# A change to a kernel

A Trainium2 kernel in raw Bass. Each change is traced through the code before it is run; then its result is given, and at the end why.

## The inputs

From the reference program:

~~~python
D_MODEL = 1024
BATCH = 1
SEQ = 1024
DEPTH = 1
GLA_HEADS = 4
GLA_DV = D_MODEL // GLA_HEADS
GLA_DK = GLA_DV // 2
GLA_RANK = 16
GLA_TAU = 16.0
GLA_CHUNK = 64
SWA_HD = 64
SWA_HEADS = D_MODEL // SWA_HD
SWA_KV_HEADS = 2
SWA_WINDOW = 128
ROPE_DIM = SWA_HD // 4
ROPE_THETA = 500000.0
D_FF = 2816
CONV_W = 3
N_BRANCH = 2
LN_EPS = 1e-5
RMS_EPS = 1e-6
ALPHA = (2.0 * DEPTH) ** 0.25
BETA = (8.0 * DEPTH) ** -0.25
N_MOD = 6
SPLITS = (
    GLA_HEADS * GLA_DK,
    GLA_HEADS * GLA_DK,
    GLA_HEADS * GLA_DV,
    GLA_HEADS * GLA_DV,
    GLA_RANK,
    SWA_HEADS * SWA_HD,
    SWA_KV_HEADS * SWA_HD,
    SWA_KV_HEADS * SWA_HD,
    N_BRANCH * D_MODEL,
)
D_IN = sum(SPLITS)
SPLIT_POINTS = tuple(int(v) for v in np.cumsum(SPLITS)[:-1])
_first_inputs = first_inputs
_narrow_inputs = first_inputs
DEPTH_2 = 2
GRID_W = 64
CTX_LEN = 256
N_EVEN = (DEPTH_2 + 1) // 2
N_ODD = DEPTH_2 // 2
NORM_EPS = 1e-6
ROPE_BASE = 10000.0
RET_HEADS = 8
RET_HD = 64
RWKV_HEADS = 8
def setup_inputs(seed=0):
    out = dict(first_inputs(seed))
    for name, value in second_inputs(seed + 1).items():
        if name != "x":
            out[name + "_2"] = value
    return out
def setup_inputs(seed=0):
    import zlib
    import numpy as np
    out = dict(_drawn_inputs(seed))
    spreads = {}
    factors = {}
    for name, (base, spread) in spreads.items():
        noise = np.random.default_rng([zlib.crc32(name.encode()), seed]).standard_normal(out[name].shape)
        drawn = base * np.exp(spread * noise) if base else spread * noise
        out[name] = __import__('jax').numpy.asarray(drawn.astype(out[name].dtype))
    for name, factor in factors.items():
        out[name] = (out[name] * factor).astype(out[name].dtype)
    return out
~~~

## The kernel

This version passes the check below. Parts that the changes do not touch are left out, as marked.

~~~python
import math
from collections import namedtuple
from contextlib import ExitStack, contextmanager
import numpy as np
import concourse.bass as bass
from concourse import mybir
F32 = mybir.dt.float32
I32 = mybir.dt.int32
U32 = mybir.dt.uint32
F32R = mybir.dt.float32r
ALU = mybir.AluOpType
ACT = mybir.ActivationFunctionType
AX_X = mybir.AxisListType.X
P = 128
D = 1024
KC = D // P
SEQ = 1024
# ... lines 18 to 20 left out
ALL = CTX + SEQ
# ... lines 22 to 25 left out
DMA = 16
@contextmanager
def stage(nc, name, *signals):
    sems = {s: nc.alloc_semaphore(f"{name}_{s}") for s in signals}
    with ExitStack() as mem:
        def sb(label, shape, dt=F32):
            return mem.enter_context(nc.sbuf_tensor(f"{name}_{label}", shape, dt))
        def ps(label, shape=(P, 512), dt=F32):
            return mem.enter_context(nc.psum_tensor(f"{name}_{label}", list(shape), dt))
        with nc.Block() as block:
            yield block, namedtuple("Signals", signals)(**sems), sb, ps
    nc.clear_and_free_semaphores(list(sems.values()))
    nc.all_engine_barrier()
# ... lines 39 to 49 left out
def gemm_units(s, sb, ps, hi, lo, w, strips, plan):
# ... lines 51 to 64 left out
    def load(eng, c):
# ... lines 66 to 124 left out
GH, GDK, GDV, CH = 4, 128, 256, 64
# ... lines 126 to 128 left out
def project_stage(nc, name, ident, parts, w, tiles, kinds, hi=None, lo=None, gates=None, alpha=1.0, affine=None, norm="rms", final=None):
# ... lines 130 to 135 left out
    with stage(nc, name, "const", "cols", "w0", "w1", "w2", "w3", "w_hi", "w_lo", "x_even", "x_odd", "silu", "gated", "turned", "y_hi", "y_lo", "mm", "r_out", "res_even", "res_odd", "var", "std", "normed", "root", "xn", "back", "h", "h_hi", "h_lo", "kept_even", "kept_odd") as (block, s, sb, ps):
# ... lines 137 to 174 left out
        def _(sp):
# ... lines 176 to 194 left out
            load_x(0)
            for k in range(KC):
# ... lines 197 to 203 stand in the diff
            load_res(1)
            in_order(step)
        @block.gpsimd
        def _(pool):
# ... lines 208 to 215 left out
            for m, k in enumerate(kinds):
                pool.dma_start(gate_rows[:, m], k.gate.partition_broadcast(P)).then_inc(s.const, DMA)
                for c, v in enumerate((k.scale, k.shift, k.weight)):
                    if v is not None:
                        pool.dma_start(cols[:, m, c, :], col_view(v), allow_slow_non_contiguous=True).then_inc(s.const, DMA)
            if affine:
                pool.dma_start(g_row[:], affine[0].partition_broadcast(P)).then_inc(s.const, DMA)
                pool.dma_start(b_row[:], affine[1].partition_broadcast(P)).then_inc(s.const, DMA)
            if final is not None:
                pool.dma_start(f_row[:], final.partition_broadcast(P)).then_inc(s.const, DMA)
# ... lines 226 to 230 left out
        def _(pe):
            def step(what, t):
                if what == "turn":
                    if gates:
                        pe.wait_ge(s.gated, t + 1)
# ... lines 236 to 266 left out
        def _(act):
# ... lines 268 to 274 left out
            def step(what, t):
# ... lines 276 to 297 left out
                if what == "h" and hi is not None:
# ... lines 299 to 304 left out
                    for k in range(KC):
                        act.activation(h[:, k, :], pb[k // 4][:, (k % 4) * P:(k % 4 + 1) * P], ACT.Identity,
                                       scale=cols[:, m, 0, k:k + 1], bias=cols[:, m, 1, k:k + 1])
# ... lines 308 to 315 left out
        def _(dve):
            def gated(t):
# ... lines 318 to 345 left out
            def step(what, t):
# ... lines 347 to 379 left out
                if what == "last":
                    dve.wait_ge(s.std, (t + 1) * n_norms)
# ... lines 382 to 399 left out
            gated(0)
            gated(1)
# ... lines 402 to 409 left out
def gla_stage(nc, ident, P1, w_lr, b_lr, norm_g, t_prefix, t_suffix, t_causal, YB, Y1):
    PERIOD = (("mask", 0), ("state_a", 0), ("gsum", 1), ("turn_q", 1), ("turn_k", 1), ("dmid", 1), ("exp", 1), ("attend", 0), ("kv_b", 0),
              ("mid", 1), ("gates", 0), ("silu", 1), ("ops", 1), ("kmid", 1), ("scores", 1), ("state_b", 0), ("square", 0), ("var", 0),
              ("kv_a", 1), ("y", 0), ("out", 0), ("load", 3))
    def in_order(part):
        for t in range(-1, NT):
            for what, later in PERIOD:
                if 0 <= t + later < NT:
# ... lines 418 to 424 stand in the diff
        yb = sb("yb", [P, 2, D])
        lr = sb("lr", [P, NT, 16])
# ... lines 427 to 445 left out
        S = sb("S", [P, 3, GH, GDV])
        sq = sb("sq", [P, GDV])
# ... lines 448 to 456 left out
        def _(sp):
            def part(what, t):
                if what != "load":
                    return
                if t >= 3:
                    sp.wait_ge(s.kv, 2 * (t - 3) + 2)
                    sp.wait_ge(s.gated, t - 2)
                sp.dma_start(x_all[:, t % 3], P1[t * P:(t + 1) * P, 0:C_LR]).then_inc((s.x0, s.x1, s.x2)[t % 3], DMA)
# ... lines 465 to 469 left out
            part("load", 0)
            sp.dma_start(causal[:], t_causal).then_inc(s.const, DMA)
            for h in range(GH):
                sp.dma_start(g_row[:, h, :], norm_g.partition_broadcast(P)).then_inc(s.const, DMA)
            part("load", 1)
            in_order(part)
        @block.gpsimd
        def _(pool):
            def load(t):
                par, tile = t % 2, slice(t * P, (t + 1) * P)
                if t >= 2:
                    pool.wait_ge(s.e_gate, t - 1)
                pool.dma_start(ga[:, par], P1[tile, C_GA:C_GB]).then_inc((s.ga_even, s.ga_odd)[par], DMA)
                pool.dma_start(gb[:, par], P1[tile, C_GB:C_GB + D]).then_inc((s.gb_even, s.gb_odd)[par], DMA)
                pool.dma_start(yb[:, par], YB[tile, :]).then_inc((s.gb_even, s.gb_odd)[par], DMA)
# ... lines 485 to 498 stand in the diff
            load(1)
            in_order(part)
            pool.wait_ge(s.stored_even, NT // 2 * DMA)
            pool.wait_ge(s.stored_odd, NT // 2 * DMA)
        @block.tensor
        def _(pe):
            def part(what, t):
# ... lines 506 to 540 left out
                if what in ("kv_a", "kv_b"):
                    half = slice(0, CH) if what == "kv_a" else slice(CH, P)
# ... lines 543 to 574 left out
            def part(what, t):
                par = t % 2
                if what == "exp":
                    act.wait_ge(s.gcum, t + 1)
                    if t >= 2:
                        act.wait_ge(s.state, 2 * t - 2)
                    act.activation(e_cum[:, par], bank[1][:], ACT.Exp).then_inc(s.cum_out, 1)
                    act.wait_ge(s.gsuf, t + 1)
                    if t:
                        act.wait_ge(s.ops, t)
                    act.activation(e_suf[:], bank[0][:], ACT.Exp).then_inc(s.e_cum, 1)
                if what == "mid":
                    act.wait_ge(s.dmid, t + 1)
                    if t:
                        act.wait_ge(s.kmid, t)
                    act.activation(e_up[:], dmid[:], ACT.Exp)
                    act.activation(e_dn[:], dmid[:], ACT.Exp, scale=-1.0).then_inc(s.e_mid, 1)
                if what == "silu":
                    x_in(act, t)
                    if t >= 2:
                        act.wait_ge(s.y, t - 1)
                    act.activation(eg[:, par, 0], x_all[:, t % 3, C_R:C_R + D], ACT.Silu)
                    act.wait_ge((s.ga_even, s.ga_odd)[par], (t // 2 + 1) * DMA)
                    act.activation(eg[:, par, 1], ga[:, par], ACT.Sigmoid).then_inc(s.e_gate, 1)
                    act.wait_ge((s.gb_even, s.gb_odd)[par], (t // 2 + 1) * (2 * DMA))
                    act.activation(gb[:, par], gb[:, par], ACT.Sigmoid).then_inc(s.b_gate, 1)
                if what == "square":
                    act.wait_ge(s.o_done, t + 1)
                    if t:
                        act.wait_ge(s.y, t)
                    for h in range(GH):
                        act.activation(sq[:], head(6, h), ACT.Square, accum_out=ss[:, h:h + 1])
                        act.drain()
                    act.sem_inc(s.sq, 1)
                    act.wait_ge(s.var, t + 1)
                    act.activation(rs[:], ss[:], ACT.Sqrt).then_inc(s.std, 1)
# ... lines 611 to 627 left out
        def _(dve):
            scale = float(GDK) ** -0.5
            def part(what, t):
# ... lines 631 to 637 left out
                if what == "ops":
# ... lines 639 to 649 left out
                    dve.scalar_tensor_tensor(qmid[:], bank[2][:], scale, e_up[:], ALU.mult, ALU.mult)
# ... lines 651 to 669 left out
                if what == "gates":
                    dve.wait_ge(s.e_gate, t + 1)
# ... lines 672 to 677 stand in the diff
                if what == "y":
                    dve.wait_ge(s.std, t + 1)
                    dve.reciprocal(rs[:], rs[:])
                    dve.drain()
                    if t >= 2:
                        dve.wait_ge((s.stored_even, s.stored_odd)[par], t // 2 * DMA)
# ... lines 684 to 689 stand in the diff
            dve.sem_inc(s.init, 1)
            dve.memset(S[:, 0], 0.0)
# ... lines 692 to 700 left out
ROPE_F = 8
# ... lines 702 to 739 left out
def in_stage(nc, ident, t_eye, padded, src, w_first, b_first, w_in, P1, pos, sinks, t_mask, t_first, t_freq, YB, conds, mods):
    with stage(nc, "g_in", "id_in", "zero", "pad_out", "c_in", "c_silu", "f0", "f1", "f2", "f3", "f4", "f5", "f6", "f7", "bias_T", "row_mm", "rows", "cond", "silu", "rows_in", "cols_T", "cols", "in_even", "in_odd", "var", "std", "xn", "in_T", "h", "h_hi", "h_lo",
# ... lines 742 to 761 left out
        rope = sb("rope", [P, 4, 18, ROPE_F])
# ... lines 763 to 1300 left out
def down_stage(nc, ident, fT, w, x_in, ctx, X2, gate, affine, kinds, hi, lo):
    blocks = len(PASSES) * FC
    after = blocks + 2
# ... lines 1304 to 1329 left out
        for what, lag in lags:
# ... lines 1331 to 1333 left out
    with stage(nc, "down", "const", "cols", "raw_even", "raw_odd", "f_hi", "w_hi", "f_lo", "w_lo", "mm", "evac", "x_even", "x_odd", "var", "std",
# ... lines 1335 to 1363 left out
        def _(sp):
            def load(b):
# ... lines 1366 to 1429 left out
        def _(act):
# ... lines 1431 to 1440 left out
            def piece(what, n):
# ... lines 1442 to 1446 left out
                if what == "back":
# ... lines 1448 to 1452 left out
                    for k in range(KC):
                        act.activation(h[:, k, :], pt[k // 4][:, (k % 4) * P:(k % 4 + 1) * P], ACT.Identity,
                                       scale=cols[:, m, 0, k:k + 1], bias=cols[:, m, 1, k:k + 1])
# ... lines 1456 to 1540 left out
U_RQ, U_RV, U_RZ, U_WZ, U_SHIFT, SHIFT_W, EVEN_IN = 0, 1024, 1536, 2048, 2560, 1792, 4352
HN, HD = 8, 64
# ... lines 1543 to 1610 left out
def retention_tables():
# ... lines 1612 to 1615 left out
    rope = np.zeros((ALL, 2, 32), np.float32)
    rope[:CTX, 0] = 1.0
    rope[CTX:, 0], rope[CTX:, 1] = np.cos(ang), np.sin(ang)
    sk, tq = np.arange(P)[:, None], np.arange(P)[None, :]
    dist = np.stack([np.maximum(tq - sk, 0), tq >= sk, np.maximum(sk - tq, 0), sk >= tq], 1).astype(np.float32)
# ... lines 1621 to 1623 left out
    return rope.reshape(ALL, 64), dist, q_pos, k_pos
def retention_stage(nc, ident, U2, decay, t_rope, t_dist, t_qpos, t_kpos, YB2):
    FIRST = (("rotate", 1), ("turn", 1), ("copy", 1), ("kd", 1), ("kv", 1), ("score", 1), ("keep", 1), ("silu", 1), ("am", 0), ("forward", 0), ("load", 5))
    SECOND = (("backward", 2), ("place", 2), ("qd", 2), ("out", 1), ("square", 0), ("var", 0), ("root", 0), ("y", 0), ("store", 0))
    def in_order(part):
        for t in range(-1, NTA):
# ... lines 1630 to 1635 left out
            if t == 4:
                part("q_exp", 0)
        for n in range(-2, NTA):
# ... lines 1639 to 1645 stand in the diff
        v = sb("v", [P, NTA, 512])
        z = sb("z", [P, NTA, 512])
        am = sb("am", [P, NTA, 2, 4, P])
# ... lines 1649 to 1655 left out
        dist = sb("dist", [P, 4, P])
        qpos = sb("qpos", [P, 2, P])
        kpos = sb("kpos", [P, 2])
        lg_all = sb("lg_all", [P, 2, HN])
        lg_half = sb("lg_half", [P, 2, 4])
        kdec = sb("kdec", [P, 2, HN, 1])
        gch = sb("gch", [P, 2, 4, 1])
# ... lines 1663 to 1668 left out
        sq = sb("sq", [P, HN, HD])
# ... lines 1670 to 1677 left out
        qk_in = (s.qk0, s.qk1, s.qk2, s.qk3)
        v_in = (s.v0, s.v1, s.v2, s.v3, s.v4)
        @block.sync
        def _(sp):
            def part(what, t):
                if what == "load":
                    if t >= 4:
                        sp.wait_ge(s.turned, t - 3)
                        sp.wait_ge(s.k_dec, t - 3)
                    sp.dma_start(qk[:, t % 4], U2[t * P:(t + 1) * P, 0:1024]).then_inc(qk_in[t % 4], DMA)
                if what == "store":
# ... lines 1689 to 1704 stand in the diff
            in_order(part)
            sp.wait_ge(s.stored_even, NTA // 2 * DMA)
            sp.wait_ge(s.stored_odd, NTA // 2 * DMA)
        @block.gpsimd
        def _(pool):
            def follow(to, of, d):
                pool.tensor_tensor(carry[:], kv[:, of, d], gch[:, d].broadcast_to([P, 4, HD]), ALU.mult)
                pool.drain()
# ... lines 1713 to 1718 stand in the diff
                if what == "backward" and 0 < t < NTA - 1:
                    follow(BWD_ORDER[t], BWD_ORDER[t - 1], 1)
                if what == "place":
                    u, par = BWD_ORDER[t], t % 2
                    if t >= 2:
                        pool.wait_ge(s.y_done, t - 1)
                    for a in range(2):
                        e = slice(a * HD, (a + 1) * HD)
                        if u:
                            pool.tensor_copy(st[e, par, 0, :, e], kv[e, u - 1, 0])
                        if t:
                            pool.tensor_copy(st[e, par, 1, :, e], kv[e, BWD_ORDER[t - 1], 1])
# ... lines 1731 to 1737 stand in the diff
            in_order(part)
        @block.tensor
        def _(pe):
            def part(what, t):
                if what == "turn":
# ... lines 1743 to 1745 left out
                    if t:
                        pe.wait_ge(s.qk, t)
                    for half, dst in ((0, pq), (512, pk)):
                        for b in range(4):
                            op = pe.transpose(dst[:, b, :], qk[:, t % 4, half + b * P:half + (b + 1) * P], ident[:])
# ... lines 1751 to 1760 left out
                if what == "score":
                    pe.wait_ge(s.qk, t + 1)
                    if t:
                        pe.wait_ge(s.am, t)
                    for h in range(HN):
                        half = slice(h % 2 * HD, (h % 2 + 1) * HD)
                        op = pe.matmul(pa[h % 2][:, h // 2, :], kT[half, t % 2, h // 2, :], qT[half, t, h // 2, :], start=True, stop=True)
                    op.then_inc(s.scores, 1)
                if what == "out":
# ... lines 1770 to 1782 left out
                    op.then_inc(s.y_done, 1)
            in_order(part)
        @block.scalar
        def _(act):
            def part(what, t):
                if what == "copy":
                    act.wait_ge(s.turned, t + 1)
                    if t >= 2:
                        act.wait_ge(s.scores, t - 1)
                    act.activation(qT[:, t], pq[:], ACT.Copy)
                    act.activation(kT[:, t % 2], pk[:], ACT.Copy).then_inc(s.qk, 1)
                if what == "keep":
                    act.wait_ge(s.kv, t + 1)
                    for d in range(2):
                        for a in range(2):
                            e = slice(a * HD, (a + 1) * HD)
                            op = act.activation(kv[e, t, d], pkv[d][e, :, e], ACT.Copy)
# ... lines 1800 to 1805 stand in the diff
                    act.drain()
                    act.sem_inc(s.dmat, 1)
                if what == "q_exp":
                    for d in range(2):
                        for b in range(4):
                            act.activation(qdec[:, d, b, :], qpos[:, d, :], ACT.Exp, scale=lg_half[:, d, b:b + 1])
                    act.drain()
                    act.sem_inc(s.q_exp, 1)
                if what == "silu" and t == NTA - 1:
                    act.wait_ge(s.z_in, DMA)
                    for n in range(NTA // 2):
                        op = act.activation(z[:, 2 * n:2 * n + 2], z[:, 2 * n:2 * n + 2], ACT.Silu)
                    op.then_inc(s.silu, 1)
                if what == "square":
                    act.wait_ge(s.y_done, t + 1)
                    if t:
                        act.wait_ge(s.y, t)
                    for h in range(HN):
                        act.activation(sq[:, h], po[t % 3][:, h // 2, h % 2 * HD:(h % 2 + 1) * HD], ACT.Square, accum_out=ss[:, h:h + 1])
                    act.drain()
                    act.sem_inc(s.sq, 1)
# ... lines 1827 to 1835 stand in the diff
            in_order(part)
        @block.vector
        def _(dve):
            def part(what, t):
                if what == "rotate":
                    dve.wait_ge(qk_in[t % 4], (t // 4 + 1) * DMA)
                    if t == NTC:
                        dve.wait_ge(s.rope, DMA)
                    heads = qk[:, t % 4].rearrange("p (h d) -> p h d", d=HD)
# ... lines 1845 to 1861 left out
                if what == "dist_mask":
                    dve.wait_ge(s.dmat, 1)
# ... lines 1864 to 1913 left out
def rwkv_prep_stage(nc, ident, U2, U2q, w0, w2, a0, a2, kk_w, ka, rk_w, PC, PD, t_feats, t_decay, w1, b1, f1, w2h, b2, f2, w3, t_fwd, KS):
# ... lines 1915 to 1953 left out
        for what, n in order():
# ... lines 1955 to 1965 left out
    with stage(nc, "prep", "const", "rows_in", "x_even", "x_odd", "near_even", "near_odd", "mixed", "keyed", "root", "tanh", "turned", "tT",
# ... lines 1967 to 1975 left out
        sq = sb("sq", [P, HN, HD])
# ... lines 1977 to 1991 left out
        dec = ws[:, 5 * SEQ:6 * SEQ].rearrange("p (b c) -> p b c", b=2)
# ... lines 1993 to 2037 left out
            def part(what, t):
                if what == "front":
                    sp.dma_start(feats[0:33], t_feats).then_inc(s.f_const, DMA)
                    sp.dma_start(w1s[:], w1).then_inc(s.f_const, DMA)
                    load_near(0)
                    load_x(0)
                    load_dec(0)
                    load_dec(1)
                    load_near(1)
                    load_x(1)
                if what == "mix":
                    store_rv(t)
                    if t + 2 < NTA:
                        load_near(t + 2)
                if what == "scale" and t + 2 < NT:
                    load_dec(t + 2)
                if what == "scale" and t == NT - 1:
                    load_w(0)
                    load_w(1)
                if what == "dots" and t + 2 < NTA:
                    load_x(t + 2)
                if what == "spec_out" and t % 4 == 3 and t // 4 + 2 < FCH:
                    load_w(t // 4 + 2)
# ... lines 2061 to 2067 left out
            def part(what, t):
                par = t % 2
                if what == "dots":
                    pool.wait_ge(s.scaled_out, t + 1)
                    pool.wait_ge(s.k_done, t + 1)
                    tile, done = slice(t * P, (t + 1) * P), (s.stored_even, s.stored_odd)[par]
                    pool.dma_start(PC[tile, 1024:1536], okk[:, par]).then_inc(done, DMA)
                    pool.dma_start(PC[tile, 1536:], dots[:, par]).then_inc(done, DMA)
                    pool.dma_start(PD[:, tile, :].rearrange("d p n -> p d n"), od[:, par].rearrange("p d a n -> p d (a n)")).then_inc(done, DMA)
                if what == "spec_out":
                    pool.wait_ge(s.s_out, t + 1)
                    fr, o, n = t // 4, t // 2 % 2, t % 2
                    pool.dma_start(KS[o, fr * P:(fr + 1) * P, n * 2 * HYW:(n + 1) * 2 * HYW], so[:, par].rearrange("p a c -> p (a c)")).then_inc((s.ks_even, s.ks_odd)[par], DMA)
# ... lines 2081 to 2085 left out
        def _(pe):
            def part(what, t):
# ... lines 2088 to 2123 left out
                if what == "lora":
# ... lines 2125 to 2127 left out
                    for n, d in ((0, 0), (0, 1), (1, 0), (1, 1)):
                        half = slice(d * 64, (d + 1) * 64)
# ... lines 2130 to 2143 left out
            def part(what, t):
                par = t % 2
                if what == "sine":
                    act.wait_ge(s.arg, t + 1)
                    act.activation(hid, arg, ACT.Sin).then_inc(s.sine, 1)
                if what == "low":
                    act.wait_ge(s.mixed, t + 1)
                    if t:
                        act.wait_ge(s.turned, t)
                    act.activation(td[:, 0, :], x[:, par, 1536:1664], ACT.Tanh)
                    act.activation(td[:, 1, :], x[:, par, 1664:1792], ACT.Copy)
                    act.drain()
                    act.sem_inc(s.tanh, 1)
                    if t:
                        act.wait_ge(s.ring, 4 * t)
                    act.wait_ge(s.turned, t + 1)
                    act.activation(tT[:], pt, ACT.Copy).then_inc(s.tT, 1)
                if what == "norm":
                    act.wait_ge(s.keyed, t + 1)
                    for h in range(HN):
                        act.activation(sq[:, h], kk[:, h], ACT.Square, accum_out=ss[:, h])
                    act.drain()
                    act.activation(ss[:], ss[:], ACT.Sqrt).then_inc(s.root, 1)
                if what == "lora_out":
                    act.wait_ge(s.lora_b, t + 1)
                    act.activation(sg[:], sg[:], ACT.Sigmoid).then_inc(s.sig, 1)
                    act.drain()
                    if t >= 2:
                        act.wait_ge((s.stored_even, s.stored_odd)[par], t // 2 * (3 * DMA))
                    act.activation(od[:, par, :, 0], sg[:, 0], ACT.Copy, scale=-math.exp(-0.5)).then_inc(s.scaled_out, 1)
                if what == "spec_out":
                    act.wait_ge(s.s_mm, t + 1)
                    if t >= 2:
                        act.wait_ge(s.s_out, t - 1)
                    act.activation(odd[:, par], acc[:, 2 * par + 1], ACT.Copy).then_inc(s.odd_out, 1)
# ... lines 2179 to 2292 left out
        before = (j < t) if d == 0 else (j > t)
# ... lines 2294 to 2306 left out
def rwkv_stage(nc, ident, PC, PD, t_sums, t_ends, t_pairs, t_level, t_eye16, AD, TD, RW, U2, ln_w, ln_b, YB2):
# ... lines 2308 to 2311 left out
    halves = [slice(0, HD), slice(HD, P)]
# ... lines 2313 to 2315 left out
    for u in DONE[2:NTA - 2]:
        GATED.append(max(GATED[-1] + 1, last_unit[u] + 2))
# ... lines 2318 to 2326 stand in the diff
    LATER = ("y_end", "y_load_z", "y_center", "y_square", "y_bonus")
    sums_at = PERIOD.index(("T1_out", 0))
    ENDING = tuple(p for p in PERIOD[:sums_at] if p[0] not in LATER) + PERIOD[sums_at:sums_at + 1]
# ... lines 2330 to 2336 stand in the diff
        if count > 0:
            eng.wait_ge(sem, count)
# ... lines 2339 to 2348 left out
        for what, n in FINAL:
# ... lines 2350 to 2357 left out
    def half(image, g):
        return image.rearrange("(h g x) -> g h x", g=2, x=HALF_IMAGE)[g, :, 0:HD * HD].rearrange("h (p t) -> p h t", p=HD)
# ... lines 2360 to 2366 stand in the diff
        xd = sb("xd", [P, 2, 3, 512])
        sums = sb("sums", [P, 2, P])
# ... lines 2369 to 2389 left out
        X = sb("X", [P, HN, HD])
# ... lines 2391 to 2396 left out
        yx = sb("yx", [P, 2, 512])
        yo = sb("yo", [P, 512])
        yv = sb("yv", [P, HN, HD])
        yz = sb("yz", [P, 512])
        yw = sb("yw", [P, 2, 512])
        ydots = sb("ydots", [P, 2, HN, 1])
        ymeans = sb("ymeans", [P, 2, HN, 1])
        yvars = sb("yvars", [P, 2, HN, 1])
        by_head = lambda t: t.rearrange("p (h d) -> p h d", d=HD)
        own_in, own_z = {K8: s.y_in_8, K9: s.y_in_9}, {K8: s.y_in_z_8, K9: s.y_in_z_9}
        other_in = lambda n: xd[:, n - K8, 2] if n >= K8 else yo[:]
        v_in = lambda n: by_head(xd[:, n - K8, 0]) if n >= K8 else yv[:]
        z_in = lambda n: xd[:, n - K8, 1] if n >= K8 else yz[:]
# ... lines 2410 to 2418 left out
        def _(sp):
            sp.dma_start(sums[:], t_sums.rearrange("d p t -> p d t")).then_inc(s.summing, DMA)
            sp.dma_start(ends[:], t_ends.rearrange("d p n -> p d n")).then_inc(s.summing, DMA)
            def part(what, n, i, d):
                if what == "load_in":
# ... lines 2424 to 2434 left out
                    if n == 1:
                        sp.wait_ge(s.init, 1)
                        for k in range(2):
                            for c in range(2):
                                for g, rs in enumerate(halves):
                                    sp.dma_start(half(TD[c][k], g), T0[rs, k]).then_inc(s.zeroed, DMA)
                    if n == 2:
                        sp.dma_start(yw[:, 0], ln_w.partition_broadcast(P)).then_inc(s.y_const, DMA)
                        sp.dma_start(yw[:, 1], ln_b.partition_broadcast(P)).then_inc(s.y_const, DMA)
# ... lines 2444 to 2447 left out
                if what == "tri_out":
                    sp.wait_ge(s.a_out, n * HN + HN)
                    wait(sp, (s.dg_f, s.dg_b)[d], i * DMA)
                    for g, rs in enumerate(halves):
                        sp.dma_start(half(AD[d], g), A[rs, n % 4, :, 0, rs]).then_inc((s.a_st_f, s.a_st_b)[d], DMA)
# ... lines 2453 to 2465 left out
                if what == "inv_in":
# ... lines 2467 to 2469 left out
                    for k, dst in enumerate((T0, TT0)):
                        for g, rs in enumerate(halves):
                            sp.dma_start(dst[rs, d], half(TD[d][k], g)).then_inc((s.t_in_f, s.t_in_b)[d], DMA)
                if what == "y_load":
                    tile = slice(i * P, (i + 1) * P)
                    if n >= 2:
                        sp.wait_ge((s.y_stored_even, s.y_stored_odd)[n % 2], n // 2 * DMA)
                    if n >= K8:
                        sp.wait_ge(s.ew, UNITS)
# ... lines 2479 to 2489 stand in the diff
                        sp.wait_ge(s.ew, UNITS)
                        sp.wait_ge(s.gsum, 2 * UNITS)
                        sp.wait_ge(s.y_bonus, n - 1)
                    else:
                        wait(sp, s.y_done, n)
                    for dst, src in ((v_in(n).rearrange("p h d -> p (h d)"), PC[tile, 512:1024]), (ydots[:, d, :, 0], PC[tile, 1536:1536 + HN]), (z_in(n), U2[tile, U_WZ:U_SHIFT])):
                        sp.dma_start(dst, src).then_inc(own_z[n] if n >= K8 else s.y_in_z, DMA)
            in_order(part)
        @block.gpsimd
        def _(pool):
# ... lines 2500 to 2502 left out
            def part(what, n, i, d):
                if what == "gain" and n >= 2:
                    pool.wait_ge(s.exps, 2 * n + 2)
                    wait(pool, s.mc, n - 3)
                    pool.tensor_tensor(gain[:, n % 4], ecol[:, (n - 2) % 4, :, 0], ecol[:, n % 4, :, 1], ALU.mult)
                    pool.drain()
                    pool.sem_inc(s.gain, 1)
# ... lines 2510 to 2527 stand in the diff
            in_order(part)
            pool.wait_ge(s.stored_f, NTA * DMA)
            pool.wait_ge(s.stored_b, NTA * DMA)
            pool.wait_ge(s.y_stored_even, NTA // 2 * DMA)
            pool.wait_ge(s.y_stored_odd, NTA // 2 * DMA)
        @block.tensor
        def _(pe):
            pe.wait_ge(s.summing, 2 * DMA)
            def part(what, n, i, d):
# ... lines 2537 to 2547 left out
                if what in ("turn0", "turn1"):
                    first, turned = (0, s.turned0) if what == "turn0" else (2, s.turned1)
                    pe.wait_ge(s.ew, n + 1)
                    pe.wait_ge(s.exps, 2 * n + 2)
# ... lines 2552 to 2644 left out
        def _(act):
            act.wait_ge(s.init, 1)
            def part(what, n, i, d):
# ... lines 2648 to 2693 left out
                if what == "T2_out":
# ... lines 2695 to 2699 left out
                if what == "u_out":
                    act.wait_ge(s.u_mm, n + 1)
                    act.activation(U[:], ru[:], ACT.Copy).then_inc(s.u_out, 1)
                if what == "out_out":
                    act.wait_ge(s.o_mm, n + 1)
                    if n:
                        act.wait_ge((s.stored_f, s.stored_b)[1 - d], ((n - 1) // 2 + 1) * DMA)
# ... lines 2707 to 2713 stand in the diff
                    else:
                        act.wait_ge(s.y_in_z, (n + 1) * (3 * DMA))
                    act.activation(z_in(n), z_in(n), ACT.Silu).then_inc(s.y_silu, 1)
                if what == "y_root":
                    act.wait_ge(s.y_var, n + 1)
                    act.activation(yvars[:, d], yvars[:, d], ACT.Sqrt).then_inc(s.y_std, 1)
            in_order(part)
        @block.vector
        def _(dve):
# ... lines 2723 to 2728 left out
            def substitute(d, first, last):
                tri, got = dg[:, d], inv[:, d, 0]
                for m in range(first, last):
                    j = m if d == 0 else BASE - 1 - m
                    ts, cs = (slice(j + 1, BASE), slice(0, j)) if d == 0 else (slice(0, j), slice(j + 1, BASE))
# ... lines 2734 to 2740 left out
            def part(what, n, i, d):
# ... lines 2742 to 2787 left out
                if what in ("X0_out", "X1_out"):
# ... lines 2789 to 2792 left out
                if what in ("T0_out", "T1_out"):
# ... lines 2794 to 2801 left out
                    dve.sem_inc(s.tt_out, 1)
                yn, ymean, yvar = yx[:, d], ymeans[:, d], yvars[:, d]
# ... lines 2804 to 2813 stand in the diff
                    dve.drain()
# ... lines 2815 to 2822 stand in the diff
                    dve.reciprocal(yvar, yvar)
                    dve.drain()
                    dve.tensor_tensor(yn.rearrange("p (h d) -> p h d", d=HD), yn.rearrange("p (h d) -> p h d", d=HD), yvar.broadcast_to([P, HN, HD]), ALU.mult)
# ... lines 2826 to 2832 stand in the diff
                    dve.drain()
                    dve.tensor_tensor(yn, yn, z_in(n), ALU.mult).then_inc(s.y_done, 1)
# ... lines 2835 to 2842 left out
def hyena_tables():
# ... lines 2844 to 2849 left out
    decay = np.exp(-t * deltas).astype(np.float32)
# ... lines 2851 to 2857 left out
    before, behind = np.ones((P, NT), np.float32), np.ones((P, NT), np.float32)
    before[0, 0] = 0.0
# ... lines 2860 to 3022 left out
FWD_BLOCKS, CONV_BLOCKS = 4 * FCH, 8 * FCH
TURN_FROM, PAIRS = 3, 9
INVERSE = [(q, h) for h in range(2) for q in range(3)] + [(q, h) for q in range(3, 8) for h in range(2)]
Block = namedtuple("Block", "order f n r q half t")
def hyena_na_stage(nc, ident, t_fwdb, t_inv, VX, KS, hy_bias, ZO, U3, KV3, BIAS, NA):
# ... lines 3028 to 3034 left out
    def block_at(c):
# ... lines 3036 to 3039 left out
        q, half = INVERSE[b - FWD_BLOCKS]
# ... lines 3041 to 3052 left out
    with stage(nc, "mix", "z_in", "z_hi", "z_lo", "w_0", "w_1", "w_2", "w_3", "conv_mm", "t_hi", "t_lo", "odd_out", "read", "ks_even", "ks_odd", "ks_read", "prod", "mixed", "b_row", "zb", "g_even", "g_odd",
# ... lines 3054 to 3174 left out
        def _(pool):
# ... lines 3176 to 3200 left out
            def store_rows(n):
                hp, half = divmod(n, 2)
# ... lines 3203 to 3510 left out
    rope, dist, q_pos, k_pos = retention_tables()
    sums, ends, pairs, level, eye16 = rwkv_tables()
    feats, decay, fwd, inv, fwdb = hyena_tables()
# ... lines 3514 to 3530 left out
    YB, Y1, X1, X2 = (scratch(n, SEQ, D) for n in ("YB", "Y1", "X1", "X2"))
    U2 = scratch("U2", ALL, EVEN_IN)
# ... lines 3533 to 3535 left out
    RW = scratch("RW", 2, ALL, 512)
# ... lines 3537 to 3594 left out
~~~

## The check

Each version is built for the chip and then run in the instruction-level simulator with its race detector on. The run must end, and the outputs must be finite and agree with the reference within bounds. A version can fail by a data race, a semaphore race, a deadlock, NaN or inf, wrong values, a read of memory that it has not written, or a refusal by the build. The simulator fills memory that was never written with NaN and refuses most reads of bytes that still belong to an earlier tile.

## Change 1, to the kernel above

~~~diff
--- before.py
+++ after.py
@@ -197,7 +197,7 @@
                 if k >= 4:
                     sp.wait_ge(s.w_lo, k - 3)
                 sp.dma_start(raw_of(k), w_v[:, k, :]).then_inc(w_in[k % 4], DMA)
-                if k == 3:
+                if k == 0:
                     load_x(1)
             sp.wait_ge(s.w_lo, KC)
             load_res(0)
@@ -418,7 +418,7 @@
                     part(what, t + later)
     with stage(nc, "gla", "const", "init", "lr_in", "w_in", "x0", "x1", "x2", "ga_even", "ga_odd", "gb_even", "gb_odd", "lrT", "lrT_c", "z",
                "ln", "g", "qT", "kT", "gcum", "cum_out", "gsuf", "e_cum", "dmid", "e_mid", "ops", "kmid", "scores", "masked", "kv", "state", "o_done",
-               "sq", "var", "std", "e_gate", "gated", "b_gate", "b_free", "y", "stored_even", "stored_odd") as (block, s, sb, ps):
+               "sq", "var", "std", "e_gate", "gated", "b_gate", "b_free", "y", "added", "stored_even", "stored_odd") as (block, s, sb, ps):
         x_all = sb("x_all", [P, 3, C_LR])
         ga = sb("ga", [P, 2, D])
         gb = sb("gb", [P, 2, D])
@@ -485,14 +485,8 @@
             def part(what, t):
                 par = t % 2
                 if what == "out":
-                    pool.wait_ge(s.b_gate, t + 1)
-                    pool.tensor_tensor(yb[:, par], yb[:, par], gb[:, par], ALU.mult)
-                    pool.drain()
-                    pool.wait_ge(s.y, t + 1)
-                    yf = y[:, par].rearrange("p h v -> p (h v)")
-                    pool.tensor_tensor(yf, yf, yb[:, par], ALU.add)
-                    pool.drain()
-                    pool.dma_start(Y1[t * P:(t + 1) * P, :], yf).then_inc((s.stored_even, s.stored_odd)[par], DMA)
+                    pool.wait_ge(s.added, t + 1)
+                    pool.dma_start(Y1[t * P:(t + 1) * P, :], y[:, par].rearrange("p h v -> p (h v)")).then_inc((s.stored_even, s.stored_odd)[par], DMA)
                     if t + 2 < NT:
                         load(t + 2)
             load(0)
@@ -672,6 +666,8 @@
                     dve.tensor_tensor(eg[:, par, 1], eg[:, par, 1], g_row[:].rearrange("p h v -> p (h v)"), ALU.mult)
                     dve.drain()
                     dve.tensor_tensor(eg[:, par, 0], eg[:, par, 0], eg[:, par, 1], ALU.mult).then_inc(s.gated, 1)
+                    dve.wait_ge(s.b_gate, t + 1)
+                    dve.tensor_tensor(yb[:, par], yb[:, par], gb[:, par], ALU.mult)
                 if what == "var":
                     dve.wait_ge(s.sq, t + 1)
                     dve.tensor_scalar(ss[:], ss[:], 1.0 / GDV, 1e-6, ALU.mult, ALU.add).then_inc(s.var, 1)
@@ -684,6 +680,9 @@
                     for h in range(GH):
                         op = dve.scalar_tensor_tensor(y[:, par, h, :], head(6, h), rs[:, h:h + 1], eg[:, par, 0, h * GDV:(h + 1) * GDV], ALU.mult, ALU.mult)
                     op.then_inc(s.y, 1)
+                    dve.drain()
+                    yf = y[:, par].rearrange("p h v -> p (h v)")
+                    dve.tensor_tensor(yf, yf, yb[:, par], ALU.add).then_inc(s.added, 1)
                     dve.drain()
             dve.memset(lrT[:], 1.0)
             dve.drain()
@@ -1639,7 +1638,7 @@
             for what, later in SECOND:
                 if 0 <= n + later < NTA:
                     part(what, n + later)
-    with stage(nc, "ret", "const", "rope", "z_in", "exps", "dec", "kdec", "gch", "dmat", "q_exp", "qk0", "qk1", "qk2", "qk3", "v0", "v1", "v2", "v3", "v4",
+    with stage(nc, "ret", "const", "pos_in", "rope", "z_in", "exps", "dec", "kdec", "gch", "dmat", "q_exp", "qk0", "qk1", "qk2", "qk3", "v0", "v1", "v2", "v3", "v4",
                "rot", "turned", "qk", "k_dec", "kv", "kv_out", "scores", "am", "silu", "state", "q_dec", "y_done", "sq", "var", "std", "y",
                "stored_even", "stored_odd") as (block, s, sb, ps):
         qk = sb("qk", [P, 4, 1024])
@@ -1689,16 +1688,14 @@
                     u = BWD_ORDER[t]
                     sp.wait_ge(s.y, t + 1)
                     sp.dma_start(YB2[u * P:(u + 1) * P, 0:512], y[:, t % 2].rearrange("p h d -> p (h d)")).then_inc((s.stored_even, s.stored_odd)[t % 2], DMA)
-            for a in range(2):
-                half = decay.rearrange("d (b a) -> a d b", a=2)[a]
-                sp.dma_start(lg_half[a * HD:(a + 1) * HD], half.partition_broadcast(HD), allow_slow_non_contiguous=True).then_inc(s.const, DMA)
+            part("load", 0)
             sp.dma_start(lg_all[:], decay.partition_broadcast(P)).then_inc(s.const, DMA)
             sp.dma_start(kpos[:], t_kpos).then_inc(s.const, DMA)
-            part("load", 0)
-            sp.dma_start(dist[:], t_dist).then_inc(s.const, DMA)
-            sp.dma_start(qpos[:], t_qpos.partition_broadcast(P)).then_inc(s.const, DMA)
             for n in range(4):
                 sp.dma_start(v[:, 2 * n:2 * n + 2], U2[2 * n * P:(2 * n + 2) * P, 1024:1536].rearrange("(t p) n -> p t n", p=P)).then_inc(v_in[n], DMA)
+                if n == 0:
+                    sp.dma_start(dist[:], t_dist).then_inc(s.pos_in, DMA)
+                    sp.dma_start(qpos[:], t_qpos.partition_broadcast(P)).then_inc(s.pos_in, DMA)
                 if n < 3:
                     part("load", n + 1)
             sp.dma_start(v[:, 8:10], U2[8 * P:10 * P, 1024:1536].rearrange("(t p) n -> p t n", p=P)).then_inc(s.v4, DMA)
@@ -1713,6 +1710,9 @@
                 pool.tensor_tensor(kv[:, to, d], kv[:, to, d], carry[:], ALU.add)
                 pool.drain()
             def part(what, t):
+                if what == "forward" and t == 0:
+                    pool.wait_ge(s.qk, 2)
+                    pool.dma_start(z[:], U2[:, U_RZ:U_WZ].rearrange("(t p) n -> p t n", p=P)).then_inc(s.z_in, DMA)
                 if what == "forward" and t:
                     pool.wait_ge(s.kv_out, t + 1)
                     follow(t, t - 1, 0)
@@ -1731,7 +1731,6 @@
                     pool.drain()
                     pool.sem_inc(s.state, 1)
             pool.dma_start(rp[:], t_rope[CTX:].rearrange("(t p) (c f) -> p t c f", p=P, c=2)).then_inc(s.rope, DMA)
-            pool.dma_start(z[:], U2[:, U_RZ:U_WZ].rearrange("(t p) n -> p t n", p=P)).then_inc(s.z_in, DMA)
             pool.memset(st[:], 0.0)
             pool.drain()
             pool.wait_ge(s.gch, 1)
@@ -1800,6 +1799,7 @@
                     act.drain()
                     act.sem_inc(s.kv_out, 1)
                 if what == "dist_exp":
+                    act.wait_ge(s.pos_in, 2 * DMA)
                     for d in range(2):
                         for h in range(HN):
                             act.activation(dtmp[:, d, h, :], dist[:, 2 * d, :], ACT.Exp, scale=lg_all[:, d, h:h + 1])
@@ -1827,9 +1827,12 @@
                 if what == "root":
                     act.wait_ge(s.var, t + 1)
                     act.activation(rs[:, :, 0], ss[:], ACT.Sqrt).then_inc(s.std, 1)
-            act.wait_ge(s.const, 6 * DMA)
-            act.activation(lg_all[:], lg_all[:], ACT.Exp)
-            act.activation(lg_half[:], lg_half[:], ACT.Exp).then_inc(s.exps, 1)
+            act.wait_ge(s.const, 2 * DMA)
+            for a in range(2):
+                e = slice(a * HD, (a + 1) * HD)
+                act.activation(lg_half[e], lg_all[e].rearrange("p d (b a) -> p a d b", a=2)[:, a], ACT.Exp)
+            act.drain()
+            act.activation(lg_all[:], lg_all[:], ACT.Exp).then_inc(s.exps, 1)
             act.wait_ge(s.dec, 1)
             act.activation(kdec[:], kdec[:], ACT.Exp).then_inc(s.kdec, 1)
             act.activation(gch[:, :, :, 0], lg_half[:], ACT.Exp, scale=float(P)).then_inc(s.gch, 1)
@@ -2318,9 +2321,9 @@
     END, K8, K9 = UNITS - 1, NTA - 2, NTA - 1
     BY_TILE = [(h + 4 * (g ^ turn), g) for turn in range(2) for h in range(HN // 2) for g in range(2)]
     PERIOD = (("inv_in", 0), ("keep", -1), ("right", -1), ("X2", -1), ("right_out", -1), ("X2_out", -1), ("tri_in", 1), ("turn1", 2), ("solve0", 1), ("solve1", 1), ("y_var", 1),
-              ("T2", -1), ("turn1_out", 2), ("T2_out", -1), ("y_silu", 1), ("y_root", 1), ("turn0", 2), ("X0", 0), ("X0_out", 0), ("u", -1), ("turn0_out", 2),
+              ("T2", -1), ("turn1_out", 2), ("T2_out", -1), ("y_silu", 1), ("y_gain", 1), ("y_root", 1), ("turn0", 2), ("X0", 0), ("X0_out", 0), ("u", -1), ("turn0_out", 2),
               ("pairs0", 2), ("T0", 0), ("solve2", 1), ("pairs1", 2), ("u_out", -1), ("pairs0_out", 2), ("load_in", 3), ("y_load", 0), ("pairs2", 2),
-              ("T0_out", 0), ("out", -1), ("pairs1_out", 2), ("solve3", 1), ("pairs3", 2), ("pairs2_out", 2), ("y_scale", 1), ("X1", 0),
+              ("T0_out", 0), ("out", -1), ("pairs1_out", 2), ("solve3", 1), ("pairs3", 2), ("pairs2_out", 2), ("y_scale", 1), ("y_bias", 1), ("X1", 0), ("y_sum", 0),
               ("m", -1), ("sums", 3), ("flip", 1), ("inv_out", 1), ("pairs3_out", 2), ("X1_out", 0), ("before", 3), ("load_v", 2), ("scale", 0), ("out_out", -1), ("sums_out", 3),
               ("m_out", -1), ("y_end", 1), ("y_load_z", 0), ("y_center", 0), ("y_square", 0), ("y_bonus", 0), ("T1", 0), ("late", 3), ("late_out", 3), ("gain", 3), ("T1_out", 0),
               ("weigh", 3), ("tri_out", 2))
@@ -2330,7 +2333,7 @@
     ENDING += tuple(p for p in PERIOD if p[0] in LATER) + PERIOD[sums_at + 1:]
     FINAL = (("y_load", K8), ("y_load_z", K8), ("y_load_z", K9), ("y_var", K8 - 1), ("y_center", K8), ("y_bonus", K8), ("y_bonus", K9),
              ("keep", END), ("right", END), ("X2", END), ("right_out", END), ("X2_out", END), ("T2", END), ("T2_out", END),
-             ("y_silu", K8 - 1), ("y_root", K8 - 1), ("y_scale", K8 - 1), ("y_end", K8 - 1), ("u", END), ("u_out", END),
+             ("y_silu", K8 - 1), ("y_gain", K8 - 1), ("y_bias", K8 - 1), ("y_root", K8 - 1), ("y_scale", K8 - 1), ("y_end", K8 - 1), ("u", END), ("u_out", END),
              ("y_square", K8), ("y_silu", K8), ("y_silu", K9), ("y_var", K8), ("out", END), ("out_out", END), ("y_root", K8), ("y_scale", K8), ("y_load", K9), ("y_end", K8),
              ("y_center", K9), ("y_square", K9), ("y_var", K9), ("y_root", K9), ("y_scale", K9), ("y_end", K9))
     def wait(eng, sem, count):
@@ -2360,7 +2363,7 @@
     with stage(nc, "rwkv", "summing", "const", "init", "in_f", "in_b", "v_f", "v_b", "gsum", "before", "exps", "gain", "ew", "turned0", "turned1", "turned_out", "cleared", "amat", "a_out", "mc",
                "zeroed", "a_st_f", "a_st_b", "dg_f", "dg_b", "solved", "flipped", "t_st_f", "t_st_b", "t_in_f", "t_in_b",
                "x_mm", "x_out", "x_last", "t_mm", "tt_out", "tf_out", "tf_last", "r_mm", "r_out", "u_mm", "u_out", "o_mm", "o_out", "m_mm", "m_out", "stored_f", "stored_b",
-               "y_const", "y_in", "y_in_z", "y_in_8", "y_in_9", "y_in_z_8", "y_in_z_9", "y_centered", "y_squared", "y_silu", "y_bonus", "y_var", "y_std", "y_done", "y_stored_even", "y_stored_odd") as (block, s, sb, ps):
+               "y_const", "y_in", "y_in_z", "y_in_8", "y_in_9", "y_in_z_8", "y_in_z_9", "y_centered", "y_squared", "y_silu", "y_half", "y_bonus", "y_bonus_late", "y_biased", "y_var", "y_std", "y_done", "y_stored_even", "y_stored_odd") as (block, s, sb, ps):
         xr = sb("xr", [P, 512])
         xk = sb("xk", [P, 512])
         v = sb("v", [P, 4, 512])
@@ -2479,11 +2482,13 @@
                         sp.wait_ge(s.gsum, 2 * UNITS)
                     else:
                         wait(sp, s.y_var, n)
-                    got = own_in[n] if n >= K8 else s.y_in
                     sp.wait_ge(s.stored_f, (i + 1) * DMA)
                     sp.wait_ge(s.stored_b, (BWD_ORDER.index(i) + 1) * DMA)
-                    sp.dma_start(yx[:, d], RW[0, tile, :]).then_inc(got, DMA)
-                    sp.dma_start(other_in(n), RW[1, tile, :]).then_inc(got, DMA)
+                    if n >= K8:
+                        sp.dma_start(yx[:, d], RW[0, tile, :]).then_inc(own_in[n], DMA)
+                        sp.dma_start(other_in(n), RW[1, tile, :]).then_inc(own_in[n], DMA)
+                    else:
+                        sp.dma_start(yx[:, d], RW[0, tile, :]).then_inc(s.y_half, DMA)
                 if what == "y_load_z":
                     tile = slice(i * P, (i + 1) * P)
                     if n >= K8:
@@ -2510,18 +2515,21 @@
                 if what == "out_out":
                     pool.wait_ge(s.o_out, n + 1)
                     pool.dma_start(RW[d, tokens(i, d), :], O[:]).then_inc((s.stored_f, s.stored_b)[d], DMA)
-                if what == "y_bonus":
+                if what == "y_sum":
+                    pool.wait_ge(s.y_half, (n + 1) * DMA)
+                    pool.dma_start(yx[:, d], RW[1, i * P:(i + 1) * P, :], accum_op=ALU.add).then_inc(s.y_in, DMA)
+                if what == "y_bias":
+                    pool.wait_ge(s.y_bonus, n + 1)
+                    pool.dma_start(yv[:].rearrange("p h d -> p (h d)"), ln_b.partition_broadcast(P), accum_op=ALU.add).then_inc(s.y_biased, DMA)
+                if what == "y_bonus" and n >= K8:
                     pool.wait_ge(s.y_const, 2 * DMA)
-                    if n >= K8:
-                        pool.wait_ge(own_z[n], 3 * DMA)
-                    else:
-                        pool.wait_ge(s.y_in_z, (n + 1) * (3 * DMA))
+                    pool.wait_ge(own_z[n], 3 * DMA)
                     pool.tensor_tensor(v_in(n), v_in(n), ydots[:, d].broadcast_to([P, HN, HD]), ALU.mult)
                     pool.drain()
                     vf = v_in(n).rearrange("p h d -> p (h d)")
                     pool.tensor_tensor(vf, vf, yw[:, 1], ALU.add)
                     pool.drain()
-                    pool.sem_inc(s.y_bonus, 1)
+                    pool.sem_inc(s.y_bonus_late, 1)
                 if what == "y_end":
                     pool.wait_ge(s.y_done, n + 1)
                     pool.dma_start(YB2[i * P:(i + 1) * P, 512:1024], yx[:, d]).then_inc((s.y_stored_even, s.y_stored_odd)[d], DMA)
@@ -2707,7 +2715,19 @@
                     act.activation(O[:], ru[:], ACT.Copy).then_inc(s.o_out, 1)
                 if what == "y_square":
                     act.wait_ge(s.y_centered, n + 1)
-                    act.activation(by_head(other_in(n)), yx[:, d].rearrange("p (h d) -> p h d", d=HD), ACT.Square).then_inc(s.y_squared, 1)
+                    if n >= K8:
+                        act.activation(by_head(other_in(n)), yx[:, d].rearrange("p (h d) -> p h d", d=HD), ACT.Square).then_inc(s.y_squared, 1)
+                    else:
+                        for h in range(HN):
+                            act.activation(yo[:, h * HD:(h + 1) * HD], yx[:, d, h * HD:(h + 1) * HD], ACT.Square, accum_out=yvars[:, d, h])
+                        act.drain()
+                        act.sem_inc(s.y_squared, 1)
+                if what == "y_gain":
+                    act.wait_ge(s.y_in_z, (n + 1) * (3 * DMA))
+                    for h in range(HN):
+                        act.activation(yv[:, h], yv[:, h], ACT.Copy, scale=ydots[:, d, h])
+                    act.drain()
+                    act.sem_inc(s.y_bonus, 1)
                 if what == "y_silu":
                     if n >= K8:
                         act.wait_ge(own_z[n], 3 * DMA)
@@ -2804,10 +2824,10 @@
                 if what == "y_center":
                     if n >= K8:
                         dve.wait_ge(own_in[n], 2 * DMA)
+                        dve.tensor_tensor(yn, yn, other_in(n), ALU.add)
+                        dve.drain()
                     else:
-                        dve.wait_ge(s.y_in, (n + 1) * (2 * DMA))
-                    dve.tensor_tensor(yn, yn, other_in(n), ALU.add)
-                    dve.drain()
+                        dve.wait_ge(s.y_in, (n + 1) * DMA)
                     dve.tensor_reduce(ymean[:, :, 0], yn.rearrange("p (h d) -> p h d", d=HD), AX_X, ALU.add)
                     dve.drain()
                     dve.tensor_scalar(ymean, ymean, 1.0 / HD, None, ALU.mult)
@@ -2815,8 +2835,9 @@
                     dve.tensor_tensor(yn.rearrange("p (h d) -> p h d", d=HD), yn.rearrange("p (h d) -> p h d", d=HD), ymean.broadcast_to([P, HN, HD]), ALU.subtract).then_inc(s.y_centered, 1)
                 if what == "y_var":
                     dve.wait_ge(s.y_squared, n + 1)
-                    dve.tensor_reduce(yvar[:, :, 0], by_head(other_in(n)), AX_X, ALU.add)
-                    dve.drain()
+                    if n >= K8:
+                        dve.tensor_reduce(yvar[:, :, 0], by_head(other_in(n)), AX_X, ALU.add)
+                        dve.drain()
                     dve.tensor_scalar(yvar, yvar, 1.0 / HD, 64e-5, ALU.mult, ALU.add).then_inc(s.y_var, 1)
                 if what == "y_scale":
                     dve.wait_ge(s.y_std, n + 1)
@@ -2826,7 +2847,10 @@
                 if what == "y_end":
                     dve.drain()
                     dve.tensor_tensor(yn, yn, yw[:, 0], ALU.mult)
-                    dve.wait_ge(s.y_bonus, n + 1)
+                    if n >= K8:
+                        dve.wait_ge(s.y_bonus_late, n - K8 + 1)
+                    else:
+                        dve.wait_ge(s.y_biased, (n + 1) * DMA)
                     dve.drain()
                     dve.tensor_tensor(yn, yn, v_in(n).rearrange("p h d -> p (h d)"), ALU.add)
                     dve.wait_ge(s.y_silu, n + 1)
~~~

### Trace

1. Hunks in order.
 - project: `load_x(1)` issued at k==0 instead of k==3.
 - gla: new semaphore `added`. The product `yb*gb` and the final add move from Pool to Vector; Pool keeps the store.
 - ret: new `pos_in`. `lg_half` is computed on Scalar from `lg_all` instead of loaded. dist/qpos are reordered, and the z load moves to `forward` at t==0.
 - rwkv: new parts `y_gain` (Scalar), `y_sum` and `y_bias` (accumulating DMAs from Pool). New semaphores `y_half`, `y_bonus_late`, `y_biased`. `y_bonus` on Pool remains for n >= K8 only. `y_square` uses `accum_out` into `yvars`. `y_center` and `y_var` skip the add and the reduce for n < K8.

2. project. Tile 1 uses the other parity slot from tile 0, and its semaphore is `x_odd`. The body of `load_x` is not printed. The printed move adds no wait and changes issue order only.

3. gla, is yb loaded before Vector multiplies it? Scalar waits gb_even/odd for `(t // 2 + 1) * (2 * DMA)`, which covers both gb and yb, then raises `b_gate`. Vector waits `b_gate` t+1. For t=0 that is 32, both transfers.
 Is the product finished before the add? `y` drains after the reciprocal and again before the add, so yes.
 Reloading: Pool waits `added` t+1 before `load(t + 2)`, and the add follows the multiply on Vector past those drains, so gb and yb are free.
 The y slot is protected by `stored_*` at `t // 2 * DMA` before Vector rewrites it, and the store follows `added`.

4. ret, counts. `const` now receives lg_all and kpos, 2*16 = 32, and Scalar waits `2 * DMA`. The old six were two lg_half, lg_all, kpos, dist and qpos; dist and qpos now raise `pos_in` to 32, and `dist_exp` waits for that. `dist_mask` waits `dmat`, which follows it. No other printed wait uses `const`.
 The `lg_half[e]` source, `lg_all[e]` seen as p a d b at a, gives [64,2,4] with b stepping two heads: the same values the old DMA fetched. `act.drain()` separates these reads from the in-place Exp of lg_all. `exps` rises on the last op, after that drain. Start partitions 0 and 64 agree on both sides.

5. ret, z. `forward` at t=0 follows `copy` for tiles 0 and 1 in `in_order` (lag 1, from t=-1), so `s.qk` reaches 2 without Pool's help. Scalar waits `z_in` before Silu on the last tile. No cycle appears.

6. rwkv, y_sum. sp loads RW[0] into yx[:, d] after waiting y_stored, `y_var`, `stored_f` and `stored_b`. Pool waits `y_half` (n+1)*16, then adds RW[1] by DMA, and Vector waits `y_in` (n+1)*16. The Trainium skill's DMA page says an accumulating DMA needs the earlier writer's semaphore and must be issued from GpSimd; both hold.
 Could two loads share `y_half` in flight? y_load(n+1) waits `y_var` n+1, which lies behind y_in and y_half of n, so no.

7. y_square for n=0: eight Squares write separate yo slices, with `accum_out=yvars[:, d, h]` of shape [P,1], then a drain and `y_squared`. Vector scales yvars after that. Slot d was last read by y_scale(n-2), which precedes y_center(n) on Vector with drains between. This order holds.

8. y_gain and y_bias. Scalar waits `y_in_z` (n+1)*48, scales yv, drains, and raises `y_bonus`. Pool waits `y_bonus` n+1 and adds ln_b straight from DRAM; Vector waits `y_biased` (n+1)*16. The next y_load_z waits `y_done`, which follows that wait, so yv has one writer at a time.

9. Does FINAL deadlock? sp's y_load_z(K9) waits `y_bonus` n-1 = 8, now supplied by y_gain(7), which stands later in the list. On Scalar, the printed parts ahead of y_gain(7) need no later sp load: y_silu(7) and y_gain(7) use y_load_z(7), issued earlier. Pool stalls in y_bonus(K9) until then, and y_bias(7) follows. Vector's `y_bonus_late` reaches 1 and 2 from K8 and K9. No cycle is seen.

10. Waits removed with the old y_bonus. For every n it held `pool.wait_ge(s.y_const, 2 * DMA)`. yw is filled by two sp DMAs at load_in n==2, raising `y_const`. y_bias no longer needs yw[:, 1]. But Vector's y_end for n < K8 still executes `dve.tensor_tensor(yn, yn, yw[:, 0], ALU.mult)`. What orders that read after the ln_w DMA?

11. For n < K8 the printed Vector y parts wait for y_in, y_squared, y_std, y_biased and y_silu; none is y_const. y_in, y_half and y_in_z belong to other DMAs. The DMA page says a later DMA's completion on one queue proves nothing about an earlier one's, so later sp loads give no order.
 In the old kernel Pool waited y_const in y_bonus(0), then went on to `gain`/`s.gain` and out_out. Signals from those could carry the order to Vector in a later period. Now Pool runs no y_bonus until K8, so that path is gone for n=0 to 7.

12. Could another line close it? The Vector preamble and several sums/turn parts are left out, as are a few sp and Pool lines; a y_const wait there cannot be excluded. The only printed y_const wait is in Pool's K8/K9 branch, which comes after the first Vector reads. The new `y_biased` wait stands after the multiply, and its chain (y_gain, y_in_z) does not contain y_const anyway.

13. Weighing. gla, ret and the accumulating DMAs close by their semaphores, and operands and shapes look legal. The open fault is y_end at n=0: Vector reads yw[:, 0] with nothing printed ordering it after the DMA that writes it. The transfer should land long before, so values would be right, but a race detector should report the unordered pair. The forecast is a data race on yw, tempered by the unseen lines.

Verdict before the run: it fails with a data race (chance of passing: 40 in 100).

### Result

The version passed the check. It also gave the right result on a Trainium2 chip.

## Why change 1 passed

A near version failed with a data race:

~~~text
RaceCondition: Single-core race (core 0)
WRITE(rwkv_ydots) without proper synchronization with prior op READ(rwkv_ydots) which is Activation instruction #2101, but this WRITE is only synchronized with Activation instructions through #2086. The current op is SDMA packets on HWDGE queue of SP (qSPDynamicHW) engines 0,1,2,3,4,5,6,7,8,9,10,11,12,13,14,15 (#873 on engine 0).
Prior Instruction I-29086 : ACT Activation wait:S[rwkv_y_in_z]>=384 out=[dt.float32@rwkv_yv_set:[[512, 128], [1, 64]]] in=[dt.float32@rwkv_yv_set:[[512, 128], [1, 64]], 0, dt.float32@rwkv_ydots_set+8:[[16, 128], [1, 1]], 0] func=ActivationFunctionType.Copy 
[cut]
~~~

From that version to this one:

~~~diff
--- before.py
+++ after.py
@@ -2364,5 +2364,5 @@
                "zeroed", "a_st_f", "a_st_b", "dg_f", "dg_b", "solved", "flipped", "t_st_f", "t_st_b", "t_in_f", "t_in_b",
                "x_mm", "x_out", "x_last", "t_mm", "tt_out", "tf_out", "tf_last", "r_mm", "r_out", "u_mm", "u_out", "o_mm", "o_out", "m_mm", "m_out", "stored_f", "stored_b",
-               "y_const", "y_in", "y_in_z", "y_in_8", "y_in_9", "y_in_z_8", "y_in_z_9", "y_centered", "y_squared", "y_silu", "y_half", "y_bonus", "y_biased", "y_var", "y_std", "y_done", "y_stored_even", "y_stored_odd") as (block, s, sb, ps):
+               "y_const", "y_in", "y_in_z", "y_in_8", "y_in_9", "y_in_z_8", "y_in_z_9", "y_centered", "y_squared", "y_silu", "y_half", "y_bonus", "y_bonus_late", "y_biased", "y_var", "y_std", "y_done", "y_stored_even", "y_stored_odd") as (block, s, sb, ps):
         xr = sb("xr", [P, 512])
         xk = sb("xk", [P, 512])
@@ -2530,5 +2530,5 @@
                     pool.tensor_tensor(vf, vf, yw[:, 1], ALU.add)
                     pool.drain()
-                    pool.sem_inc(s.y_bonus, 1)
+                    pool.sem_inc(s.y_bonus_late, 1)
                 if what == "y_end":
                     pool.wait_ge(s.y_done, n + 1)
@@ -2849,5 +2849,5 @@
                     dve.tensor_tensor(yn, yn, yw[:, 0], ALU.mult)
                     if n >= K8:
-                        dve.wait_ge(s.y_bonus, n + 1)
+                        dve.wait_ge(s.y_bonus_late, n - K8 + 1)
                     else:
                         dve.wait_ge(s.y_biased, (n + 1) * DMA)
~~~

The riskiest place is the reuse of `ydots[:, 1]`. For tile K9 (n = 9, d = 1) sp runs `sp.wait_ge(s.y_bonus, n - 1)`, a wait for 8, and then loads new `ydots[:, d, :, 0]`. The previous reader of that slot is `y_gain` of n = 7, through `scale=ydots[:, d, h]`.

In this version only Scalar's `y_gain` raises `y_bonus`, once per tile, so 8 means that gains 0 to 7 have drained. Pool raises `y_bonus_late` instead, and Vector waits for `n - K8 + 1`, which is 1 and then 2.

In the near version Pool ended `y_bonus` of K8 with `pool.sem_inc(s.y_bonus, 1)` on the same semaphore. Seven gains plus that increment also make 8, so sp could reload the slot before gain 7 had read it. The message names that pair: an Activation with `rwkv_y_in_z>=384` (8 × 48, so n = 7) reading `rwkv_ydots_set+8`, against an SP write.

The deciding rule comes from the code: a count identifies a reader only if no other increment can supply it. The message confirms it.

The trace in hindsight. Step 11 went wrong, and the forecast of step 13 rests on it. It held that "a later DMA's completion on one queue proves nothing about an earlier one's". The DMA page's example is a later k = 1 transfer after a k = 16 one. The page also says a semaphore increment lands only after every earlier write from that SDMA engine. The 128-partition `yw` and `yx` loads both take k = 16, so full completion of a later sp load covers earlier `yw` writes on every engine. Vector's `y_in` chain, awaited before the read, contains such a load; `y_biased` is awaited only after the multiply. This likely closes the `yw[:, 0]` read; the run does not name the pair, and an unseen wait is possible.

Step 8's "next y_load_z waits `y_done`" holds only below K8; K8 and K9 wait `y_bonus`. Its conclusion about yv stands, because those two load into `xd` instead, but they do reuse `ydots`, which the step does not check. Step 9 read that wait for deadlock only and never asked whose data it protects, though its supplier was named correctly.

To carry over. When a semaphore's increments move to another engine, check that every remaining wait's count can be met only by the reader it protects. Before calling a DMA unordered, compare k and issue order with later awaited DMAs on the same queue and the same engines.
